# A change to a kernel

A Trainium2 kernel in raw Bass. Each change is traced through the code before it is run; then its result is given, and at the end why.

## The inputs

From the reference program:

~~~python
D_MODEL = 1024
BATCH = 1
SEQ = 128
DEPTH = 1
DEC_BATCH = 1
DEC_SEQ = 1024
PAST_LEN = 256
GRID_W = 64
MIX_WIDTH = D_MODEL
GM_HEADS = 4
GM_HEAD_DIM = 128
GM_WIDTH = GM_HEADS * GM_HEAD_DIM
GM_CHUNK = 128
DN_HEADS = 4
DN_HEAD_K = 128
DN_HEAD_V = 128
DN_WIDTH = DN_HEADS * DN_HEAD_V
DN_QKV = 2 * DN_HEADS * DN_HEAD_K + DN_HEADS * DN_HEAD_V
DN_DIRS = 2
DN_CHUNK = 64
DN_CONV = 3
ROPE_BASE = 10000.0
IN_COLS = 2 * GM_WIDTH + DN_QKV + DN_WIDTH + 2 * DN_DIRS * DN_HEADS
IN_SPLITS = (GM_WIDTH, 2 * GM_WIDTH, 2 * GM_WIDTH + DN_QKV, 2 * GM_WIDTH + DN_QKV + DN_WIDTH,
             2 * GM_WIDTH + DN_QKV + DN_WIDTH + DN_DIRS * DN_HEADS)
PEER_HEADS = 8
PEER_NKEYS = 128
PEER_N = PEER_NKEYS * PEER_NKEYS
PEER_DKEY = 256
PEER_TOPK = 16
PEER_BLOCK = 128
EPS = 1e-6
kernel_name = "hymba_gmlp_gdn_peer_diffusion_step"
~~~

The reference program's inputs, by name, type and shape:

~~~text
x_prompt: float32 [1, 128, 1024]
x_sample: float32 [1, 1024, 1024]
state_delta: float32 [1, 1, 2, 4, 128, 128]
c: float32 [1, 1024]
c_ctx: float32 [1024]
w_mod: float32 [1, 1024, 6144]
b_mod: float32 [1, 6144]
g_pre_mix: float32 [1, 1024]
g_post_mix: float32 [1, 1024]
g_pre_ffn: float32 [1, 1024]
g_post_ffn: float32 [1, 1024]
w_in: float32 [1, 1024, 3088]
w_out: float32 [1, 1024, 1024]
gm_ws: float32 [1, 4, 128, 128]
gm_bs: float32 [1, 4, 128]
dn_conv: float32 [1, 3, 1536]
dn_a_log: float32 [1, 2, 4]
dn_dt_bias: float32 [1, 2, 4]
dn_norm: float32 [1, 128]
peer_wq: float32 [1, 1024, 2048]
peer_keys: float32 [1, 8, 2, 128, 128]
peer_u: float32 [1, 16384, 1024]
peer_v: float32 [1, 16384, 1024]
~~~

## The kernel

This version passes the check below. Parts that the changes do not touch are left out, as marked.

~~~python
from contextlib import ExitStack
import concourse.bass as bass
import numpy as np
from concourse import mybir
ALU = mybir.AluOpType
ACT = mybir.ActivationFunctionType
F32 = mybir.dt.float32
F32R = mybir.dt.float32r
U32 = mybir.dt.uint32
AX = mybir.AxisListType
P = 128
D = 1024
KB = D // P
TILES = 9
T = TILES * P
TC = 384
NTC = T // TC
PICKED = 3
DENSE = TILES - PICKED
TD = DENSE * P
FIRST = PICKED * P
# ... lines 22 to 27 left out
STRIP = 32
STRIPS = P // STRIP
HEADS = 4
HW = HEADS * P
UNITS = 8
GROUPS = 2
# ... lines 34 to 36 left out
SLOTS = PH * TOPK
# ... lines 38 to 54 left out
class Stage:
    def __init__(self, core, name):
        self.core = core
        self.nc, self.name, self.stack = core.nc, name, ExitStack()
    def sb(self, name, shape, dt=F32):
        return self.stack.enter_context(self.nc.sbuf_tensor(f"{self.name}_{name}", shape, dt))
    def psum(self, name, shape, dt=F32):
        return self.stack.enter_context(self.nc.psum_tensor(f"{self.name}_{name}", shape, dt))
    def sem(self, name):
        self.core.sems.append(self.nc.alloc_semaphore(f"{self.name}_{name}"))
        return self.core.sems[-1]
# ... lines 66 to 73 left out
        self.engine, self.sem, self.n = engine, sem, 0
# ... lines 75 to 82 left out
        last = core.nc.tensor.matmul(bank[:, k * P:(k + 1) * P], col, core.ident[:], start=True, stop=True)
    return last
def stage_start(core, high, low):
    nc, dram = core.nc, core.dram
    BUFS, RING, CHUNK = 4, 4, 2 * P
# ... lines 88 to 90 left out
    with Stage(core, "start") as st:
# ... lines 92 to 105 left out
        cols = [st.psum(f"cols{i}", [P, 4, P]) for i in range(2)]
# ... lines 107 to 135 left out
        def _(pool):
# ... lines 137 to 139 left out
            link(nc.gpsimd.affine_select(out=core.ident[:], in_=core.ident[:], compare_op=ALU.not_equal, fill=1.0,
                                         base=0, pattern=[[-1, P]], channel_multiplier=1))
        @block.scalar
        def _(act):
            def columns_of(n):
                act.wait_ge(col_made, n + 1)
                some = msum[:].rearrange("p a k g -> p (a k) g")[:, 2 * n:2 * n + 2, :]
                src = cols[n % 2][:, 0:2, :].rearrange("p b (g r) -> p b g r", g=GROUPS)[:, :, :, 0]
# ... lines 148 to 226 left out
        def _(pe):
# ... lines 228 to 238 left out
            for n in range(NCH):
# ... lines 240 to 242 left out
                for k in range(KB):
                    strip = 32 * (k % 4)
# ... lines 245 to 261 left out
def stage_front(core, out, xh, xl):
    nc, dram = core.nc, core.dram
    TW = 264
# ... lines 265 to 267 left out
    QKV = 12
# ... lines 269 to 278 left out
    def user_before(u):
        return max([w for w in range(u) if set(slots[w]) & set(slots[u])], default=-1)
# ... lines 281 to 297 left out
    with Stage(core, "front") as st:
# ... lines 299 to 349 left out
        in_sem = {u: 0 if raw_of[u] == "both" else raw_of[u] for u in range(len(units))}
# ... lines 351 to 354 left out
        def _(sp):
            def load(u):
# ... lines 357 to 359 left out
                src = dram["w_tok"][f] if kind == "gv" else dram["w_feat"][{"qkv": 0, "z": QKV, "gu": QKV + HEADS}[kind] + f]
# ... lines 361 to 375 left out
        def _(pe):
            mm = nc.tensor.matmul
            def turn(f):
                pe.wait_ge(silu_done, f + 1)
                for part in range(3):
# ... lines 381 to 383 left out
                    for t in range(4 * part, min(4 * part + 4, TILES)):
                        at = t * P + (1 if t == 0 else 3)
# ... lines 386 to 396 left out
            def sums():
                pe.wait_ge(to_act, 2)
                for d in range(2):
                    for src_m, base in ((core.tri[:, d, :], 0), (core.ones[:], 128)):
                        dst = pg[:, base:base + TILES * UNITS].rearrange("p (t u) -> p t u", t=TILES)[:, :, 4 * d:4 * d + 4]
                        last = mm(dst, src_m, g[:, :, 4 * d:4 * d + 4], start=True, stop=True)
                last.then_inc(sums_done, 1)
            for i, (u, c) in enumerate(jobs):
# ... lines 405 to 410 left out
                for j in range(KB):
                    first, final = j == 0, j == KB - 1
                    if kind == "gv":
                        dst, cols = pf[i % 4][:, 0:TW], slice(c * P, (c + 1) * P)
# ... lines 415 to 417 left out
                    else:
                        dst, cols = pf[i % 4][:, 0:TC], slice(c * TC, (c + 1) * TC)
# ... lines 420 to 432 left out
        def _(act):
# ... lines 434 to 480 left out
            for i, (u, c) in enumerate(jobs):
# ... lines 482 to 486 left out
                src = pf[i % 4]
# ... lines 488 to 664 left out
def stage_scan(core, out):
# ... lines 666 to 681 left out
    index = {(n, kind, s): i for i, (n, where, kind, s) in enumerate(items)}
# ... lines 683 to 687 left out
    base = lambda n: 1 + 21 * n
# ... lines 689 to 713 left out
    with Stage(core, "scan") as st:
        both = lambda name: [st.sb(f"{name}{s}", S4) for s in range(2)]
# ... lines 716 to 719 left out
        B, attn, M, S = twice("B"), twice("attn"), twice("M"), twice("S")
        Z = [[st.sb(f"Z{s}{l}", S4) for l in range(1, LEVELS)] for s in range(2)]
        ek, kd, new = both("ek"), both("kd"), both("new")
# ... lines 723 to 732 left out
        bank = [[st.psum(f"b{s}{i}", S4) for i in range(3)] for s in range(2)]
# ... lines 734 to 746 left out
        def at(x, s, c):
# ... lines 748 to 756 left out
        half = lambda x, l, which: joined(x, l, which) if l >= 5 else x
# ... lines 758 to 852 left out
        def _(act):
            def read_item(i):
                n, where, kind, s = items[i]
                c, src = tiles[s][n], spare[i % 2]
# ... lines 857 to 887 left out
            for n in range(TILES):
# ... lines 889 to 896 left out
                for s in range(2):
                    act.wait_ge(pe_s[s], pe_w(n))
                    nc.scalar.activation(nW[s][:], bank[s][0][:], ACT.Copy, scale=-1.0).then_inc(act_s[s], 1)
# ... lines 900 to 908 left out
        def _(dve):
            def decayed(n, s):
                c = tiles[s][n]
                dve.wait_ge(read, index[(n, "g", s)] + 1)
# ... lines 913 to 939 left out
            for n in range(TILES):
                for l in range(1, LEVELS):
                    for s in range(2):
# ... lines 943 to 945 left out
                        nc.vector.tensor_tensor(r, r, joined(bank[s][2][:], l, 1 - s), ALU.subtract).then_inc(dve_s[s], 1)
                    for s in range(2):
                        if l < TOP:
                            dve.wait_ge(pe_s[s], pe_flip(n, l))
                            nc.vector.tensor_copy(joined(V[s][:], l, s), joined(bank[s][1][:], l, s)).then_inc(dve_s[s], 1)
# ... lines 951 to 955 left out
                for s in range(2):
                    c = tiles[s][n]
                    dve.wait_ge(pe_s[s], pe_u(n))
                    nc.vector.tensor_tensor(new[s][:], bank[s][1][:], wide(at(beta, s, c)), ALU.mult).then_inc(dve_s[s], 1)
                for s in range(2):
# ... lines 961 to 968 left out
                    nc.vector.tensor_tensor(osum[s][:], osum[s][:], bank[s][1][:], ALU.add).then_inc(dve_s[s], 1)
# ... lines 970 to 989 left out
        def _(pe):
            mm = nc.tensor.matmul
            def item(i):
                n, where, kind, s = items[i]
                c, dst = tiles[s][n], spare[i % 2]
# ... lines 995 to 1002 left out
                elif kind == "kk":
                    pe.wait_ge(read, index[(n, "k", s)] + 1)
                    for h in range(HEADS):
                        last = mm(dst[:, h, :], kT[s][:, h, :], kT[s][:, h, :], start=True, stop=True)
                elif kind == "kq":
                    pe.wait_ge(read, index[(n, "q", s)] + 1)
# ... lines 1009 to 1015 left out
                elif kind == "w":
                    j = 2 * (n - 1) + s
                    pe.wait_ge(w_in[s], 16 * n)
                    for kb in range(KB):
                        strip = 32 * (kb % 4)
                        last = mm(flat[strip:strip + GROUPS, 0:CHUNK], core.cact[:, kb, :], w[s][:, kb, :],
                                  start=(kb < 4), stop=(kb >= 4), tile_position=(0, strip))
                else:
                    pe.wait_ge(read, index[(n, "w", s)] + 1)
# ... lines 1025 to 1029 left out
            def turn(n):
# ... lines 1031 to 1043 left out
            for n in range(TILES):
# ... lines 1045 to 1089 left out
                for s in range(2):
# ... lines 1091 to 1094 left out
                    pe.wait_ge(dve_s[s], dve_n(s, n, "new"))
# ... lines 1096 to 1101 left out
def stage_back(core, xh, xl):
    nc, dram = core.nc, core.dram
    with Stage(core, "back") as st:
# ... lines 1105 to 1120 left out
        py = [st.psum(f"py{i}", [P, 2, HW]) for i in range(2)]
# ... lines 1122 to 1184 left out
        def _(pool):
            for t in STEPS:
                if 0 <= t - 2 < PICKED:
                    pool.wait_ge(h_act, 4 * (t - 1))
                    pool.wait_ge(h_dve, 4 * (t - 1))
                    pool.dma_start(dram["first"][t - 2], h[:].rearrange("p k c -> p (k c)")).then_inc(first_out, 16)
# ... lines 1191 to 1199 left out
            pool.wait_ge(first_out, 16 * PICKED)
        @block.scalar
        def _(act):
# ... lines 1203 to 1220 left out
            def high_cat(t):
# ... lines 1222 to 1225 left out
                nc.scalar.activation(ch[t % 2][:], cat[:], ACT.Copy).then_inc(cat_high, 1)
            square_o(0)
            root_o(0)
            for g in range(GROUPS):
                act.wait_ge(gate_spread, g + 1)
                nc.scalar.activation(gate[:, g, :], py[g][:].rearrange("p a b -> p (a b)"), ACT.Copy).then_inc(gate_read, 1)
            for k in range(KB):
                act.wait_ge(wo_in[k % 4], 16 * (k // 4 + 1))
                nc.scalar.activation(woh[:, k, :], raw[k % 4], ACT.Copy).then_inc(wo_high, 1)
# ... lines 1235 to 1239 left out
            for t in STEPS:
# ... lines 1241 to 1250 left out
                if inside(t - 2):
                    act.wait_ge(h_act, 4 * (t - 1))
                    act.wait_ge(h_dve, 4 * (t - 1))
                    nc.scalar.activation(xh[:, :, cols_of(t - 2)], h[:], ACT.Copy).then_inc(x_high, 1)
# ... lines 1255 to 1340 left out
        def _(pe):
# ... lines 1342 to 1349 left out
            def project(t):
# ... lines 1351 to 1355 left out
                for k in range(KB):
                    if t == 0:
                        pe.wait_ge(wo_low, k + 1)
                    for half in range(2):
                        dst, c = py[t % 2][:, half, :], slice(half * HW, (half + 1) * HW)
# ... lines 1361 to 1384 left out
def stage_queries(core, xh, xl):
# ... lines 1386 to 1390 left out
    with Stage(core, "query") as st:
# ... lines 1392 to 1416 left out
        def _(sp):
            for n in range(WN):
# ... lines 1419 to 1421 left out
                if n == 1:
                    sp.dma_start(keys[:], dram["peer_keys"]).then_inc(keys_in, 16)
                    for g in range(PICKED):
                        sp.dma_start(h0[:, g, :], dram["first"][g]).then_inc(first_in, 16)
            sp.wait_ge(rows_made, 2 * PICKED)
# ... lines 1427 to 1439 left out
        def _(act):
            def high(n):
# ... lines 1442 to 1444 left out
                nc.scalar.activation(wh[n % 2][:], w[n % 2][:], ACT.Copy).then_inc(w_high, 1)
# ... lines 1446 to 1448 left out
            for g in range(GR):
                if g > 0:
                    act.wait_ge(s_made, TILES * g)
                for b in range(GH):
                    for c in range(NTC):
                        act.wait_ge(q_made, i + 1)
                        nc.scalar.activation(q[:, b, c * TC:(c + 1) * TC], pq[i % 4][:, 0:TC], ACT.Copy).then_inc(q_read, 1)
# ... lines 1456 to 1458 left out
                if g == 0:
                    for n in range(2 * PICKED):
                        act.wait_ge(rows_turned, n + 1)
                        nc.scalar.activation(rows[:, n // 2, n % 2, :], ps[n % 4][:], ACT.Copy).then_inc(rows_made, 1)
# ... lines 1463 to 1481 left out
        def _(pe):
            mm = nc.tensor.matmul
            i = 0
            for g in range(GR):
                for b in range(GH):
# ... lines 1487 to 1489 left out
                    for c in range(NTC):
                        if i >= 4:
                            pe.wait_ge(q_read, i - 3)
                        cols = slice(c * TC, (c + 1) * TC)
                        dst = pq[i % 4][:, 0:TC]
# ... lines 1495 to 1500 left out
                if g == 0:
                    pe.wait_ge(first_in, 16 * PICKED)
# ... lines 1503 to 1509 left out
                if g == 0:
                    pe.wait_ge(keys_in, 16)
                    pe.wait_ge(rows_made, 2 * PICKED)
# ... lines 1513 to 1520 left out
class Ahead:
    def __init__(self, core, st, ring, raws, first, xh, xl):
        self.nc, self.dram, self.ring, self.first, self.xh, self.xl = core.nc, core.dram, ring, first, xh, xl
# ... lines 1524 to 1533 left out
    def load(self, queue, n, at):
# ... lines 1535 to 1537 left out
        queue.dma_start(self.Ur[i][:], self.dram["peer_u"][n + self.first]).then_inc(self.u_in[i], 16)
    def store(self, sp, n):
        for c in range(NTU):
            sp.wait_ge(self.gelu_done, NTU * n + (c + 1 + NTU))
            sp.dma_start(self.dram["acts"][n + self.first][:, chunk(c)], self.act[c][:, 0:width(c)]).then_inc(self.act_out[c], 16)
    def high(self, act, n, at):
# ... lines 1544 to 1546 left out
        self.nc.scalar.activation(self.Uh[slot][:], self.Ur[i][:], ACT.Copy).then_inc(self.u_high, 1)
    def gelu(self, act, n, chunks=range(NTU)):
        for c in chunks:
            act.wait_ge(self.u_made, NTU * n + (c + 1 + NTU * self.ring))
            act.wait_ge(self.act_out[c], 16 * (n + 1))
            self.nc.scalar.activation(self.act[c][:, 0:width(c)], self.pu[c][:, 0:width(c)], ACT.Gelu_apprx_tanh).then_inc(self.gelu_done, 1)
# ... lines 1553 to 1557 left out
    def products(self, pe, n, at, c, half=None):
        slot = at % self.ring
        mm = self.nc.tensor.matmul
        if half in (None, 0):
            pe.wait_ge(self.u_split, n + 2)
            pe.wait_ge(self.gelu_done, NTU * n + (c + 1))
        cols = slice(FIRST + chunk(c).start, FIRST + chunk(c).stop)
        dst = self.pu[c][:, 0:width(c)]
# ... lines 1566 to 1569 left out
        if half in (None, 1):
# ... lines 1571 to 1588 left out
def stage_topk(core, xh, xl):
    nc, dram = core.nc, core.dram
    K = TOPK
    HP = 2 * PH
    A = TOPK_AHEAD
    with Stage(core, "topk") as st:
# ... lines 1595 to 1609 left out
        iota = st.sb("iota", [P, K])
# ... lines 1611 to 1617 left out
        iota_done = st.sem("iota_done")
# ... lines 1619 to 1638 left out
        def _(pool):
            nc.gpsimd.iota(iota[:], [[1, K]], base=0, channel_multiplier=0, allow_small_or_imprecise_dtypes=True)\
                .then_inc(iota_done, 1)
# ... lines 1642 to 1645 left out
        def _(dve):
# ... lines 1647 to 1728 left out
            dve.wait_ge(iota_done, 1)
# ... lines 1730 to 1732 left out
        def _(act):
            def slots(t):
                act.wait_ge(turned, t + 2)
                nc.scalar.activation(core.slotT[:, :, bass.ts(t, P)], pt[:], ACT.Copy).then_inc(turned_read, 1)
# ... lines 1737 to 1759 left out
        def _(pe):
            def first(t):
# ... lines 1762 to 1767 left out
            def turn(t):
                pe.wait_ge(tile_done, t + 1)
                pe.wait_ge(turned_read, t + 1)
                nc.tensor.transpose(pt[:, 0, :], gate[:].rearrange("p h k -> p (h k)"), core.ident[:])
                for half in range(2):
                    last = nc.tensor.transpose(pt[:, 1 + half, :], num[:, half], core.ident[:])
# ... lines 1774 to 1776 left out
            first(0)
            with pe.Fori(0, TILES - 1) as t:
                others(t)
                first(t + 1)
                turn(t)
            others(TILES - 1)
            turn(TILES - 1)
def stage_gates(core, xh, xl, picked, dots, idxU):
    nc, dram = core.nc, core.dram
    TG = 4
    RING = 4
    HALF = P // 2
    BANKS = P // TG
# ... lines 1790 to 1796 left out
    with Stage(core, "gates") as st:
        iota = st.sb("iota", [P, P])
# ... lines 1799 to 1802 left out
        DOT_EVERY = DENSE * BANKS // GATE_DOTS
# ... lines 1804 to 1808 left out
        pg = [st.psum(f"pg{i}", [P, TG, P]) for i in range(RING)]
        RAWS = 2 - A % 2
        ahead = Ahead(core, st, R, RAWS, TILES * TOPK_AHEAD, xh, xl)
        iota_done = st.sem("iota_done")
# ... lines 1813 to 1816 left out
        kept = st.sem("kept")
        block = st.block()
        @block.gpsimd
        def _(pool):
            nc.gpsimd.iota(iota[:], [[1, P]], base=0, channel_multiplier=0, allow_small_or_imprecise_dtypes=True)\
                .then_inc(iota_done, 1)
# ... lines 1823 to 1829 left out
            pool.wait_ge(idx_made, PICKED)
            for n in range(2):
                u_rows(n)
            for t in range(DENSE):
                for b in range(BANKS):
                    if b in LOW_AT:
                        ahead.load(pool, t * A + (LOW_AT.index(b) + RAWS), LOW_AT.index(b))
                    if dot_after(t, b) and dot_of(t, b) + 2 < GATE_DOTS:
                        u_rows(dot_of(t, b) + 2)
            for n in range(RAWS, max(EXTRA, RAWS)):
                ahead.load(pool, DENSE * A + n, n)
            for i in range(RAWS):
                pool.wait_ge(ahead.u_in[i], 16 * ((DENSE * A + max(EXTRA, RAWS) - i + RAWS - 1) // RAWS))
        @block.vector
        def _(dve):
            ahead.begin(dve=dve)
            dve.wait_ge(iota_done, 1)
            nc.vector.scalar_tensor_tensor(out=picked[:, 1, :], in0=core.slotT[:, 1, 0:FIRST], scalar=float(P),
                                           in1=core.slotT[:, 2, 0:FIRST], op0=ALU.mult, op1=ALU.add).then_inc(kept, 1)
            nc.vector.tensor_copy(picked[:, 0, :], core.slotT[:, 0, 0:FIRST]).then_inc(kept, 1)
            dve.wait_ge(idx_turned, 1)
            for g in range(PICKED):
                nc.vector.tensor_copy(idxU[:, g, :], ahead.pu[0][:, g * P:(g + 1) * P]).then_inc(idx_made, 1)
            dve.wait_ge(row_in, 16)
            def dot(n):
                dve.wait_ge(ug_in[n % 2], 16 * (n // 2 + 1))
                nc.vector.scalar_tensor_tensor(out=ug[n % 2][:], in0=ug[n % 2][:], scalar=1.0, in1=row[:], op0=ALU.mult, op1=ALU.mult,
                                               accum_out=dots[:, 0, n:n + 1]).then_inc(dotted, 1)
            for t in range(DENSE):
                for b in range(BANKS):
                    if b in LOW_AT:
                        ahead.low(dve, t * A + LOW_AT.index(b), LOW_AT.index(b))
# ... lines 1862 to 1864 left out
                    nc.vector.tensor_tensor(one[i][:], iota[:].unsqueeze(1).to_broadcast([P, TG, P]), four, ALU.is_equal)
                    for j in range(TG):
                        slot = lambda which: core.slotT[:, which, bass.ds(t * P + (FIRST + b * TG + j), 1)]
                        last = nc.vector.tensor_scalar(scaled[i][:, j, :], iota[:], slot(1), slot(0), ALU.is_equal, ALU.mult)
# ... lines 1869 to 1871 left out
            for j in range(EXTRA):
                ahead.low(dve, DENSE * A + j, j)
        @block.tensor
        def _(pe):
            ahead.begin(pe=pe)
            pe.sem_inc(used, RING)
            pe.wait_ge(kept, 1)
            for g in range(PICKED):
                last = nc.tensor.transpose(ahead.pu[0][:, g * P:(g + 1) * P], picked[:, 1, g * P:(g + 1) * P], core.ident[:])
            last.then_inc(idx_turned, 1)
            pe.wait_ge(idx_made, PICKED)
            with pe.Fori(0, DENSE) as t:
                for b in range(BANKS):
# ... lines 1885 to 1890 left out
                    if b in UNIT_AT:
                        u = UNIT_AT.index(b)
                        n = u // (2 * NTU)
                        ahead.products(pe, t * A + n, n, u // 2 % NTU, u % 2)
            for j in range(EXTRA):
                for c in range(NTU):
                    ahead.products(pe, DENSE * A + j, j, c)
        @block.scalar
        def _(act):
# ... lines 1900 to 1904 left out
            with act.Fori(0, DENSE) as t:
                for b in range(BANKS):
                    if b % (BANKS // 2) == 0:
                        act.wait_ge(g_out[b // (BANKS // 2)], 16 * PARTS * (t + 1))
                    half, at = b // (BANKS // 2), b % (BANKS // 2) * TG
                    act.wait_ge(used, t * BANKS + (b + 1 + RING))
                    nc.scalar.activation(G[half][:, :, at:at + TG], pg[b % RING][:].rearrange("p t i -> p i t"), ACT.Copy)\
                        .then_inc(read, 1)
                    if b in HIGH_AT:
                        n = HIGH_AT.index(b) + 1
# ... lines 1915 to 1919 left out
            for j in range(EXTRA):
                if j + 1 < EXTRA:
                    ahead.high(act, DENSE * A + j + 1, j + 1)
                ahead.gelu(act, DENSE * A + j)
        def store_half(queue, t, half):
            queue.wait_ge(read, t * BANKS + ((half + 1) * (BANKS // 2) + RING))
            for part in range(0, P, P // PARTS):
                some = slice(part, part + P // PARTS)
                dst = dram["gates"][some, :, bass.ds(t * P + half * HALF, HALF)].rearrange("a b t -> b a t")
                queue.dma_start(dst, G[half][:, some, :]).then_inc(g_out[half], 16)
        @block.sync
        def _(sp):
            def tile(t):
                for n in range(A):
                    ahead.store(sp, t * A + n)
                    if n == (A - 1) // 2 - A % 2:
                        store_half(sp, t, 0)
                store_half(sp, t, 1)
            sp.dma_start(row[:], dram["rows"][:, 0:D]).then_inc(row_in, 16)
            with sp.Fori(0, DENSE) as t:
                tile(t)
            for j in range(EXTRA):
                ahead.store(sp, DENSE * A + j)
            ahead.stored(sp, DENSE * A + EXTRA)
            for i in range(2):
                sp.wait_ge(g_out[i], 16 * PARTS * (DENSE + 1))
# ... lines 1946 to 1952 stand in the diff
    LATE = PICKED * SLOTS - EARLY_DOTS
    COEF_AT = {1: 13, 2: 32}
    FROM = EARLY_DOTS // SLOTS
    row = {g: y[:, g, :] for g in range(FROM, PICKED)}
    buffers = [y[:, FROM - 1, :]]
    buffer = lambda g, j: rows_of[g % VRING][:, j, :]
    def groups_of(s):
        first = (s - 1) * RATE
        return [(g, (g - first + 1) * NY // RATE) for g in range(first, first + RATE) if 0 <= g < GROUPS_G]
    def dots_of(s):
# ... lines 1963 to 1970 stand in the diff
        twice = lambda name, shape: [[st.sb(f"{name}{i}{j}", shape) for j in range(2)] for i in range(2)]
        Vr, C, G = twice("Vr", [P, D]), twice("C", [P, TD]), two("G", [P, TD], F32)
        Vh, Vl = four(xh, 0, D), four(xl, 0, D)
# ... lines 1974 to 1996 stand in the diff
        def _(sp):
            def load(s, p):
                for j in range(2):
                    if s >= 2:
                        sp.wait_ge(v_split, 2 * (s - 2) + (j + 1))
                    sp.dma_start(Vr[p][j][:], dram["peer_v"][2 * s + j]).then_inc(v_in[p][j], 16)
                for j in range(2):
                    if s >= 2:
                        sp.wait_ge(c_split, 2 * (s - 2) + (j + 1))
                    sp.dma_start(C[p][j][:], dram["acts"][2 * s + j]).then_inc(c_in[p][j], 16)
                    if s >= 1:
                        sp.wait_ge(gated, 2 * (s - 1) + (j + 1))
# ... lines 2009 to 2011 left out
            for s in range(PAIRS):
                load(s, s % 2)
        @block.gpsimd
        def _(pool):
            def gate(s, p):
                for j in range(2):
                    pool.wait_ge(c_in[p][j], 32 * (s // 2 + 1))
                    nc.gpsimd.tensor_tensor(C[p][j][:], C[p][j][:], G[j][:], ALU.mult).then_inc(gated, 1)
            def rows(g):
                if g >= VRING:
                    pool.wait_ge(acc_made, g - VRING + 1)
                for j in range(STRIPS):
# ... lines 2024 to 2031 stand in the diff
                    pool.wait_ge(dotted, n - len(ug) + 1)
                which = idxU[:, m // SLOTS, m % SLOTS:m % SLOTS + 1]
                pool.indirect_dma_start(ug[i], None, dram["peer_u_rows"], bass.IndirectOffsetOnAxis(which, 0)).then_inc(ug_in[i], 16)
            for s in range(2):
                gate(s, s)
            for n in range(len(ug)):
                u_rows(n)
            for s in range(PAIRS):
                def fetch(r):
                    for i, n in enumerate(dots_of(s)):
                        if 2 * i + 1 == r and n + len(ug) < LATE:
                            u_rows(n + len(ug))
                for r in range(NY):
                    fetch(r)
                    if r == 3 and s + 2 < PAIRS:
                        gate(s + 2, s % 2)
                    for i, (g, at) in enumerate(groups_of(s + 1)):
                        if r + 1 == at:
                            rows(g)
        @block.scalar
        def _(act):
            def high(s, p):
                if not is_(s, 0, 1):
                    act.wait_ge(v_made, NY * (s - 1))
                for j in range(2):
                    act.wait_ge(v_in[p][j], 16 * (s // 2 + 1))
                    nc.scalar.activation(Vh[p][j], Vr[p][j][:], ACT.Copy).then_inc(v_high, 1)
                    act.wait_ge(gated, 2 * s + (j + 1))
# ... lines 2060 to 2074 stand in the diff
                        for i in range(2):
                            nc.scalar.activation(y[:, g // STRIP, i * YC:(i + 1) * YC], acc[i][:], ACT.Copy).then_inc(acc_read, 1)
        @block.vector
        def _(dve):
            def low_v(s, p, j):
                dve.wait_ge(v_high, 2 * s + (j + 1))
                nc.vector.tensor_tensor(Vl[p][j], Vr[p][j][:], Vh[p][j].bitcast(F32), ALU.subtract).then_inc(v_split, 1)
            def low_c(s, p, j):
                dve.wait_ge(c_high, 2 * s + (j + 1))
                nc.vector.tensor_tensor(Cl[p][j], C[p][j][:], Ch[p][j].bitcast(F32), ALU.subtract).then_inc(c_split, 1)
            def lows(s, p):
# ... lines 2086 to 2148 stand in the diff
            def use(s, p):
# ... lines 2150 to 2175 stand in the diff
    nc, dram = core.nc, core.dram
    PAIRS = (P - first) // 2
    NY = DENSE * 2
    YC = D // 2
    RING = 6
    TASKS, PER = EARLY_DOTS - GATE_DOTS, EARLY_RATE
    def user_before(r):
        return r - RING if r >= RING else max(q for q in range(NY) if q % RING == r) - NY
    with Stage(core, "experts") as st:
        two = lambda name, shape, dt: [st.sb(f"{name}{i}", shape, dt) for i in range(2)]
        Ur, Uh, Ul = two("Ur", [P, KB, P], F32), two("Uh", [P, KB, P], F32R), two("Ul", [P, KB, P], F32R)
        Vr, Vh, Vl = two("Vr", [P, D], F32), two("Vh", [P, D], F32R), two("Vl", [P, D], F32R)
        G = two("G", [P, TD], F32)
# ... lines 2189 to 2191 left out
        ug = [y[:, g, :] for g in range(PICKED)] + [st.sb(f"ug{i}", [P, D])[:] for i in range(2)]
# ... lines 2193 to 2195 left out
        Ch = [xh[:, 0:DENSE, i * P:(i + 1) * P] for i in range(3)]
        Cl = [xl[:, 0:DENSE, i * P:(i + 1) * P] for i in range(3)]
        by_tile = lambda c: tmp[c][:, 0:width(c)].rearrange("p (t c) -> p t c", c=P)
        tiles_of = lambda c: slice(chunk(c).start // P, chunk(c).stop // P)
        pu = [st.psum(f"pu{c}", [P, 512]) for c in range(NTU)]
        pv = [st.psum(f"pv{i}", [P, YC]) for i in range(RING)]
# ... lines 2202 to 2206 left out
        v_made, y_added, y_zero = st.sem("v_made"), st.sem("y_added"), st.sem("y_zero")
        block = st.block()
        def run(engine, step):
            step(-1, 1)
            step(0, 0)
            with engine.Fori(0, (PAIRS - 4) // 2) as i:
                step(2 * i + 1, 1)
                step(2 * i + 2, 0)
            step(PAIRS - 3, 1)
            step(PAIRS - 2, 0)
            step(PAIRS - 1, 1)
        def is_(s, *values):
            return isinstance(s, int) and s in values
# ... lines 2220 to 2222 left out
        def _(sp):
            def load(b, j, what, fresh=False):
                if what == "u":
                    if not fresh:
                        sp.wait_ge(u_split, b - 1)
                    sp.dma_start(Ur[j][:], dram["peer_u"][b + first]).then_inc(u_in[j], 16)
                elif what == "v":
                    if not fresh:
                        sp.wait_ge(v_split, b - 1)
                    sp.dma_start(Vr[j][:], dram["peer_v"][b + first]).then_inc(v_in[j], 16)
                else:
                    if not fresh:
                        sp.wait_ge(gated, NTU * (b - 1))
                    sp.dma_start(G[j][:], dram["gates"][b + first]).then_inc(g_in[j], 16)
# ... lines 2237 to 2240 left out
            def step(s, parity):
                if is_(s, PAIRS - 1):
                    return
                for j in range(2):
                    load(2 * s + 2 + j, j, "v", is_(s, -1))
                if is_(s, PAIRS - 2):
# ... lines 2247 to 2261 left out
        def _(act):
            def high_u(b, j, s):
                act.wait_ge(u_in[j], 16 * (s + 1))
                if not is_(b, 0, 1):
                    act.wait_ge(u_made, NTU * (b - 1))
                nc.scalar.activation(Uh[j][:], Ur[j][:], ACT.Copy).then_inc(u_high, 1)
            def coefficients(b, j, s, parity):
                def high(c):
                    act.wait_ge(gated, NTU * b + (c + 1))
                    nc.scalar.activation(Ch[slot(parity, j)][:, tiles_of(c), :], by_tile(c), ACT.Copy).then_inc(c_high, 1)
                if j == 0 and not is_(s, -1, 0):
                    act.wait_ge(v_made, NY * s)
                if j == 1 and not is_(s, -1):
                    act.wait_ge(v_made, NY * (s + 1))
                for c in range(NTU):
                    act.wait_ge(u_made, NTU * b + (c + 1))
                    if not is_(b, 0):
                        act.wait_ge(c_split, NTU * (b - 1) + (c + 1))
                    nc.scalar.activation(tmp[c][:, 0:width(c)], pu[c][:, 0:width(c)], ACT.Gelu_apprx_tanh).then_inc(gelu_done, 1)
# ... lines 2281 to 2285 left out
            def step(s, parity):
                if is_(s, PAIRS - 1):
                    return
                coefficients(2 * s + 2, 0, s, parity)
                if not is_(s, PAIRS - 2):
                    high_u(2 * s + 4, 0, s + 2)
                if not is_(s, -1):
                    act.wait_ge(v_made, NY * (s + 1))
                for j in range(2):
                    act.wait_ge(v_in[j], 16 * (s + 2))
                    nc.scalar.activation(Vh[j][:], Vr[j][:], ACT.Copy).then_inc(v_high, 1)
                coefficients(2 * s + 3, 1, s, parity)
                if not is_(s, PAIRS - 2):
# ... lines 2299 to 2301 left out
        def _(dve):
# ... lines 2303 to 2306 left out
            def coefficients(b, j, s, parity):
                def low(c):
                    dve.wait_ge(c_high, NTU * b + (c + 1))
                    i, ts = slot(parity, j), tiles_of(c)
                    sub(Cl[i][:, ts, :], by_tile(c), Ch[i][:, ts, :]).then_inc(c_split, 1)
# ... lines 2312 to 2322 left out
            nc.vector.memset(y[:, PICKED:TILES, :], 0.0).then_inc(y_zero, 1)
            dve.wait_ge(row_in, 16)
            made = [0]
            def dots_now(upto):
                while made[0] < min(upto, TASKS):
# ... lines 2328 to 2330 left out
                    nc.vector.scalar_tensor_tensor(out=ug[i], in0=ug[i], scalar=1.0, in1=row[:, g, :], op0=ALU.mult, op1=ALU.mult,
                                                   accum_out=dots[:, g, k:k + 1]).then_inc(dotted, 1)
                    made[0] += 1
            def step(s, parity):
# ... lines 2335 to 2339 left out
                if not is_(s, PAIRS - 1):
# ... lines 2341 to 2343 left out
                if not is_(s, -1):
                    for r in range(NY):
                        if r == 2 and s <= PAIRS - 2:
                            low_u(2 * s + 3, 1)
                        if r == 4 and s <= PAIRS - 3:
                            low_u(2 * s + 4, 0)
                        dve.wait_ge(v_made, NY * s + (r + 1))
                        if not is_(s, 0):
                            dve.wait_ge(y_added, NY * (s - 1) + (r + 1))
                        dst = y[:, r // 2 + PICKED, (r % 2) * YC:(r % 2 + 1) * YC]
                        nc.vector.tensor_tensor(dst, dst, pv[r % RING][:], ALU.add).then_inc(y_added, 1)
                        if r % 2 == 1:
                            share(2 + (r + 1) * 7 // NY)
                if is_(s, PAIRS - 1):
                    return
                for j in range(2):
                    dve.wait_ge(v_high, 2 * s + (3 + j))
                    sub(Vl[j][:], Vr[j][:], Vh[j][:]).then_inc(v_split, 1)
# ... lines 2362 to 2371 left out
        def _(pe):
            mm = nc.tensor.matmul
            def products_u(b, j):
                pe.wait_ge(u_split, b + 1)
                for c in range(NTU):
                    if not is_(b, 0):
                        pe.wait_ge(gelu_done, NTU * (b - 1) + (c + 1))
                    cols = slice(FIRST + chunk(c).start, FIRST + chunk(c).stop)
# ... lines 2380 to 2384 left out
            def products_v(s, parity):
                pe.wait_ge(c_split, 2 * NTU * s + 2 * NTU)
                pe.wait_ge(v_split, 2 * s + 2)
                for r in range(NY):
                    if not (is_(s, 0) and r < RING):
                        pe.wait_ge(y_added, NY * s + (user_before(r) + 1))
                    t, cols = r // 2, slice((r % 2) * YC, (r % 2 + 1) * YC)
# ... lines 2392 to 2396 left out
                    last.then_inc(v_made, 1)
# ... lines 2398 to 2405 left out
def stage_final(core, y):
    nc, dram = core.nc, core.dram
    RING = 4
    with Stage(core, "final") as st:
# ... lines 2410 to 2436 left out
        def _(act):
# ... lines 2438 to 2442 left out
            for g in range(GROUPS):
                act.wait_ge(gate_spread, g + 1)
                nc.scalar.activation(gate[:, g, :], pg[g][:], ACT.Copy).then_inc(gate_read, 1)
# ... lines 2446 to 2476 left out
def build(nc, dram):
# ... lines 2478 to 2482 left out
    dram["gates"] = nc.dram_tensor("gates", (P, P, TD), F32).ap()
    dram["acts"] = nc.dram_tensor("acts", (P, P, TD), F32).ap()
    dram["first"] = nc.dram_tensor("first", (PICKED, P, D), F32).ap()
    dram["rows"] = nc.dram_tensor("rows", (P, PICKED * D), F32).ap()
    with ExitStack() as stack:
        core = Core(nc, dram, stack)
        core.ident = core.keep("ident", [P, P])
        core.ones = core.keep("ones", [P, P])
        core.tri = core.keep("tri", [P, 2, P])
        core.shift_cols = core.keep("shift_cols", [P, 2, KB, GROUPS])
        core.scale_cols = core.keep("scale_cols", [P, 2, KB, GROUPS])
        core.gate_cols = core.keep("gate_cols", [P, 2, KB, GROUPS])
        core.cact = core.keep("cact", [P, KB, GROUPS])
# ... lines 2496 to 2506 left out
        with Stage(core, "peer") as pr:
# ... lines 2508 to 2513 left out
            dots = pr.sb("dots", [P, PICKED, SLOTS])
# ... lines 2515 to 2524 left out
def constants():
# ... lines 2526 to 2529 left out
    for l in range(LEVELS):
        b = 1 << l
        same = (i[:, None] // (2 * b)) == (i[None, :] // (2 * b))
        first = (i[:, None] // b) % 2 == 0
# ... lines 2534 to 2543 left out
def lay_out(i):
    a = {k: np.asarray(v) for k, v in i.items()}
    blocks = lambda w: w.reshape(-1, P, w.shape[-1]).transpose(1, 0, 2)
    cols = lambda v: v.reshape(-1, P).T
# ... lines 2548 to 2590 left out
~~~

## The check

Each version is built for the chip and then run in the instruction-level simulator with its race detector on. The run must end, and the outputs must be finite and agree with the reference within bounds. A version can fail by a data race, a semaphore race, a deadlock, NaN or inf, wrong values, a read of memory that it has not written, or a refusal by the build. The simulator fills memory that was never written with NaN and refuses most reads of bytes that still belong to an earlier tile. The race detector takes semaphore waits and drains, with what follows from them, as order. Queue order serves between TensorE's matmuls and transposes, except in the row-tile case below; on another engine it does not order a compute instruction's write after an earlier compute instruction's read, whatever the distance. It also counts as data races, when nothing orders them, two engines on one PSUM bank and 32-partition quadrant, reads included; two matmuls from different row tiles of one tiling mode into one bank and quadrant; and two Pool instructions in which different Q7 cores both read or both write the same 16 partitions, the cores being counted from each operand's start partition. A wait on an engine's compute instruction covers its earlier compute instructions. Most reads of SBUF or PSUM bytes last written under another tensor's name are refused, padding included.

## Change 1, to the kernel above

~~~diff
--- before.py
+++ after.py
@@ -1946,7 +1946,12 @@
 def stage_stored(core, xh, xl, y, blocks, picked, idx, dots, idxU):
     nc, dram = core.nc, core.dram
     PAIRS = blocks // 2
-    NY, YC, RING = DENSE * 2, D // 2, 5
+    NY, YC, RING = DENSE * 2, D // 2, 3
+    KEPT = range(2, NY, 4)
+    MOVED = [r for r in range(NY) if r not in KEPT]
+    NM = len(MOVED)
+    assert NM % RING == 0
+    BATCH = 4
     GROUPS_G = STRIP * PICKED
     VRING = 2
     RATE = 2
@@ -1963,8 +1968,10 @@
         return [n for n in range(s * LATE_RATE, (s + 1) * LATE_RATE) if n < LATE]
     def token(g, j):
         return g // STRIP * P + j * STRIP + g % STRIP
-    def user_before(r):
-        return r - RING if r >= RING else max(q for q in range(NY) if q % RING == r) - NY
+    def bank(r):
+        return kept[KEPT.index(r)] if r in KEPT else pv[MOVED.index(r) % RING]
+    def added_before(s, r):
+        return NM * s + (MOVED.index(r) + 1 - RING)
     with Stage(core, "stored") as st:
         two = lambda name, shape, dt: [st.sb(f"{name}{i}", shape, dt) for i in range(2)]
         four = lambda part, at, w: [[part[:, at + 2 * i + j, 0:w] for j in range(2)] for i in range(2)]
@@ -1974,23 +1981,27 @@
         Ch, Cl = four(xh, 4, TD), four(xl, 4, TD)
         rows_of = [st.sb(f"rows{i}", [P, STRIPS, D]) for i in range(VRING)]
         pv = [st.psum(f"pv{i}", [P, YC]) for i in range(RING)]
+        kept = [st.psum(f"kept{i}", [P, YC]) for i in range(len(KEPT))]
         acc = [st.psum(f"acc{i}", [P, YC]) for i in range(2)]
-        iota = st.sb("iota", [P, STRIP])
         coef = st.sb("coef", [P, FIRST])
         ug = buffers + [st.sb(f"ug{i}", [P, D])[:] for i in range(2)]
-        turn = st.psum("turn", [P, P])
+        turn = pv[RING - 1][:, 0:P]
+        TURN_AT = MOVED[RING - 2]
         ug_in = [st.sem(f"ug_in{i}") for i in range(len(ug))]
         dotted, row_in = st.sem("dotted"), st.sem("row_in")
-        only = [st.sb(f"only{i}", [P, STRIPS, STRIP]) for i in range(2)]
+        spread = [st.sb(f"spread{i}", [P, (BATCH * STRIPS + 1) * STRIP]) for i in range(2)]
         vg_in = [st.sem(f"vg_in{i}") for i in range(VRING)]
         dots_turned = st.sem("dots_turned")
-        iota_done, act0_done, coef_done = st.sem("iota_done"), st.sem("act0_done"), st.sem("coef_done")
-        only_made, acc_made, acc_read = st.sem("only_made"), st.sem("acc_made"), st.sem("acc_read")
+        spread_zero, act0_done, coef_done = st.sem("spread_zero"), st.sem("act0_done"), st.sem("coef_done")
+        spread_made, acc_made, acc_read = st.sem("spread_made"), st.sem("acc_made"), st.sem("acc_read")
         v_in = [[st.sem(f"v_in{i}{j}") for j in range(2)] for i in range(2)]
         c_in = [[st.sem(f"c_in{i}{j}") for j in range(2)] for i in range(2)]
         gated, c_high, v_high, c_split, v_split = (st.sem(n) for n in ("gated", "c_high", "v_high", "c_split", "v_split"))
         v_made, y_added = st.sem("v_made"), st.sem("y_added")
         block = st.block()
+        def column(g, j):
+            at = (g % BATCH * STRIPS + j + 1) * STRIP - 1 - g % STRIP
+            return spread[g // BATCH % 2][:, at:at + STRIP]
         def is_(s, *values):
             return isinstance(s, int) and s in values
         @block.sync
@@ -2024,8 +2035,8 @@
                     n = token(g, j)
                     pool.indirect_dma_start(buffer(g, j), None, dram["peer_v"].rearrange("a b d -> (a b) d"),
                                             bass.IndirectOffsetOnAxis(idx[:, n:n + 1], 0)).then_inc(vg_in[g % VRING], 16)
-            nc.gpsimd.iota(iota[:], [[1, STRIP]], base=0, channel_multiplier=0, allow_small_or_imprecise_dtypes=True)\
-                .then_inc(iota_done, 1)
+            for i in range(2):
+                nc.gpsimd.memset(spread[i][:], 0.0).then_inc(spread_zero, 1)
             def u_rows(n):
                 i, m = n % len(ug), n + EARLY_DOTS
                 if n >= len(ug):
@@ -2060,15 +2071,29 @@
                     nc.scalar.activation(Ch[p][j], C[p][j][:], ACT.Copy).then_inc(c_high, 1)
             def gelu(g):
                 act.wait_ge(dots_turned, g + 1)
-                nc.scalar.activation(coef[:, g * P:(g + 1) * P], turn[:], ACT.Gelu_apprx_tanh).then_inc(act0_done, 1)
+                nc.scalar.activation(coef[:, g * P:(g + 1) * P], turn, ACT.Gelu_apprx_tanh).then_inc(act0_done, 1)
+            def spread_out(b):
+                first = b * BATCH
+                act.wait_ge(coef_done, first // STRIP + 1)
+                if b >= 2:
+                    act.wait_ge(acc_made, (b - 1) * BATCH)
+                n = token(first, 0)
+                src = coef[:, n // P * P:(n // P + 1) * P].rearrange("p (j i) -> p i j", j=STRIPS)[:, n % P:n % P + BATCH, :]
+                dst = spread[b % 2][:].rearrange("p (g j i) -> p g j i", j=1, i=STRIP)
+                dst = dst[:, 0:BATCH * STRIPS, 0, STRIP - 1].rearrange("p (g j) -> p g j", j=STRIPS)
+                nc.scalar.activation(dst, src, ACT.Copy).then_inc(spread_made, 1)
             gelu(0)
             high(0, 0)
+            act.wait_ge(spread_zero, 2)
+            spread_out(0)
             for s in range(PAIRS):
                 for g in COEF_AT:
                     if s == COEF_AT[g]:
                         gelu(g)
                 if s + 1 < PAIRS:
                     high(s + 1, (s + 1) % 2)
+                if s > 0 and s % (BATCH // RATE) == 0 and s // (BATCH // RATE) < GROUPS_G // BATCH:
+                    spread_out(s // (BATCH // RATE))
                 for g, at in groups_of(s):
                     if g % STRIP == STRIP - 1:
                         act.wait_ge(acc_made, g + 1)
@@ -2086,63 +2111,49 @@
                 for j in range(2):
                     low_v(s, p, j)
                     low_c(s, p, j)
-            def only_of(g):
-                if g >= 2:
-                    dve.wait_ge(acc_made, g - 1)
-                for j in range(STRIPS):
-                    n, i = token(g, j), g % STRIP
-                    last = nc.vector.tensor_scalar(only[g % 2][:, j, :], iota[:], iota[:, i:i + 1], coef[:, n:n + 1],
-                                                   ALU.is_equal, ALU.mult)
-                last.then_inc(only_made, 1)
             def add(s, p):
                 for r in range(NY):
-                    dve.wait_ge(v_made, NY * s + (r + 1))
-                    if s > 0:
-                        dve.wait_ge(y_added, NY * (s - 1) + (r + 1))
-                    dst = y[:, r // 2 + PICKED, (r % 2) * YC:(r % 2 + 1) * YC]
-                    nc.vector.tensor_tensor(dst, dst, pv[r % RING][:], ALU.add).then_inc(y_added, 1)
+                    if r in MOVED or s + 1 == PAIRS:
+                        dve.wait_ge(v_made, NY * s + (r + 1))
+                        if s > 0 and r in MOVED:
+                            dve.wait_ge(y_added, NM * (s - 1) + (MOVED.index(r) + 1))
+                        dst = y[:, r // 2 + PICKED, (r % 2) * YC:(r % 2 + 1) * YC]
+                        nc.vector.tensor_tensor(dst, dst, bank(r)[:], ALU.add).then_inc(y_added, 1)
                     if s + 1 < PAIRS:
                         if r in (1, 6):
                             low_v(s + 1, 1 - p, r // 6)
                         if r in (4, 9):
                             low_c(s + 1, 1 - p, r // 9)
-                    if r == 2 and s in COEF_AT.values():
+                    if r == MOVED[RING] and s in COEF_AT.values():
                         weigh([g for g in COEF_AT if COEF_AT[g] == s][0])
-                    for g, at in groups_of(s):
-                        if r + 1 == min(at + 1, NY) and g + 2 < GROUPS_G:
-                            only_of(g + 2)
                     if r % 2 == 1 and r // 2 < len(dots_of(s)):
                         dot(dots_of(s)[r // 2])
             def weigh(g):
                 dve.wait_ge(act0_done, g + 1)
                 some = coef[:, g * P:(g + 1) * P]
                 nc.vector.tensor_tensor(some, some, picked[:, 0, g * P:(g + 1) * P], ALU.mult).then_inc(coef_done, 1)
-                dve.wait_ge(coef_done, g + 1)
             def dot(n):
                 i, m = n % len(ug), n + EARLY_DOTS
                 dve.wait_ge(ug_in[i], 16 * (n // len(ug) + 1))
                 nc.vector.scalar_tensor_tensor(out=ug[i], in0=ug[i], scalar=1.0, in1=row[m // SLOTS], op0=ALU.mult, op1=ALU.mult,
                                                accum_out=dots[:, m // SLOTS, m % SLOTS:m % SLOTS + 1]).then_inc(dotted, 1)
             lows(0, 0)
-            dve.wait_ge(iota_done, 1)
             dve.wait_ge(row_in, 16 * len(row))
             weigh(0)
-            only_of(0)
-            only_of(1)
             for s in range(PAIRS):
                 add(s, s % 2)
         @block.tensor
         def _(pe):
             mm = nc.tensor.matmul
             def gathered_products(g):
-                pe.wait_ge(only_made, g + 1)
+                pe.wait_ge(spread_made, g // BATCH + 1)
                 pe.wait_ge(vg_in[g % VRING], 16 * STRIPS * (g // VRING + 1))
                 if g > 0 and g % STRIP == 0:
                     pe.wait_ge(acc_read, g // STRIP * 2)
                 for half in range(2):
                     for j in range(STRIPS):
                         strip = slice(j * STRIP, (j + 1) * STRIP)
-                        last = mm(acc[half][strip, :], only[g % 2][:, j, :], buffer(g, j)[:, half * YC:(half + 1) * YC],
+                        last = mm(acc[half][strip, :], column(g, j), buffer(g, j)[:, half * YC:(half + 1) * YC],
                                   start=(g % STRIP == 0), stop=(g % STRIP == STRIP - 1), tile_position=(0, j * STRIP),
                                   skip_group_check=True)
                 last.then_inc(acc_made, 1)
@@ -2150,26 +2161,30 @@
                 pe.wait_ge(c_split, 2 * s + 2)
                 pe.wait_ge(v_split, 2 * s + 2)
                 for r in range(NY):
-                    if not (is_(s, 0) and r < RING):
-                        pe.wait_ge(y_added, NY * s + (user_before(r) + 1))
+                    if r in MOVED and added_before(s, r) > 0:
+                        pe.wait_ge(y_added, added_before(s, r))
+                    if r == MOVED[RING - 1] and turned_at(s) is not None:
+                        pe.wait_ge(act0_done, turned_at(s) + 1)
+                    new, end = (s == 0, s + 1 == PAIRS) if r in KEPT else (True, True)
                     t, cols = slice(r // 2 * P, (r // 2 + 1) * P), slice((r % 2) * YC, (r % 2 + 1) * YC)
                     for j in range(2):
-                        mm(pv[r % RING][:], Ch[p][j][:, t], Vh[p][j][:, cols], start=(j == 0), stop=False)
-                        mm(pv[r % RING][:], Ch[p][j][:, t], Vl[p][j][:, cols], start=False, stop=False)
-                        last = mm(pv[r % RING][:], Cl[p][j][:, t], Vh[p][j][:, cols], start=False, stop=(j == 1))
+                        mm(bank(r)[:], Ch[p][j][:, t], Vh[p][j][:, cols], start=(new and j == 0), stop=False)
+                        mm(bank(r)[:], Ch[p][j][:, t], Vl[p][j][:, cols], start=False, stop=False)
+                        last = mm(bank(r)[:], Cl[p][j][:, t], Vh[p][j][:, cols], start=False, stop=(end and j == 1))
                     last.then_inc(v_made, 1)
-                    for g in COEF_AT:
-                        if s == COEF_AT[g] and r == 0:
-                            turn_dots(g)
+                    if r == TURN_AT and s in COEF_AT.values():
+                        turn_dots(turned_at(s), s)
                     for g, at in groups_of(s):
                         if r + 1 == at:
                             gathered_products(g)
-            def turn_dots(g):
+            def turned_at(s):
+                return 0 if s == 0 else next((g for g in COEF_AT if COEF_AT[g] == s), None)
+            def turn_dots(g, s):
                 if g > 0:
                     pe.wait_ge(dotted, (g + 1) * SLOTS - EARLY_DOTS)
-                    pe.wait_ge(act0_done, g)
-                nc.tensor.transpose(turn[:], dots[:, g, :], core.ident[:]).then_inc(dots_turned, 1)
-            turn_dots(0)
+                    pe.wait_ge(y_added, added_before(s, MOVED[RING - 1]))
+                nc.tensor.transpose(turn, dots[:, g, :], core.ident[:]).then_inc(dots_turned, 1)
+            turn_dots(0, 0)
             for s in range(PAIRS):
                 use(s, s % 2)
 def stage_experts(core, xh, xl, y, first, picked, idx, dots, idxU):
~~~

### Trace

1. Hunks in order.
 - Constants: `RING` goes 5 to 3; `KEPT` = {2, 6, 10}; `MOVED` = [0,1,3,4,5,7,8,9,11]; `NM` = 9; `BATCH` = 4.
 - Helpers: `user_before` goes; `bank(r)` and `added_before(s, r)` come.
 - Tensors: three `kept` banks; `turn` becomes a view of `pv[2]`; `iota` and `only` go; two `spread` tensors of [128, 544] come. Semaphores become `spread_zero` and `spread_made`; `column(g, j)` is new.
 - Pool: two memsets replace the iota.
 - ACT: `spread_out(b)`, called once before the loop and then at even `s`.
 - DVE: `only_of` and its waits go; `add` skips kept rows except in the last pair; `weigh` moves to r = 4 and loses its wait on `coef_done`.
 - PE: `gathered_products` uses `column` and `spread_made`; `use` has new waits, new start/stop and a moved `turn_dots`.

2. PSUM space: `pv` 3 + `kept` 3 + `acc` 2 = 8 tensors of 512 fp32, which is eight banks; before it was 5 + 2 + 1 = 8. It fits. In SBUF, `spread` adds 4352 bytes, while `iota` (128) and `only` (1024) go, so growth is 3200 bytes. The total depends on lines left out.

3. Does `column` deliver the coefficient in the right column? The value for (q = g % 4, j) is written at index (4q+j)*32+31. The slice starts at (4q+j+1)*32-1-i with i = g % 32, so the value sits at offset i. The next value, at (4q+j+1)*32+31, lies beyond the slice end, and the previous one, at (4q+j)*32-1, lies before its start. For g = 3, j = 3 the slice is [508, 540), within 544. The source `"p (j i) -> p i j"` yields j*32+i for i from `first % 32`, which matches `token`. Addressing holds.

4. Are the remaining bytes of `spread` written first? Pool memsets both tensors, and `act.wait_ge(spread_zero, 2)` precedes `spread_out(0)`. PE waits `spread_made` ≥ g//4+1, which follows ACT and hence the memsets. No unwritten read arises.

5. Reuse of `spread`: batch b overwrites batch b-2, whose last group is 4b-5; `act.wait_ge(acc_made, (b - 1) * BATCH)` asks for 4b-4 completed groups, which is exact. For b = 2 that is 4, groups 0 to 3.

6. Can `spread_out` hang? Batch b is issued at s = 2b, and its first group 4b is consumed at s = 2b+1. The tight place is s = 32: `spread_out(16)` waits `coef_done` ≥ 3, which DVE's `weigh(2)` gives at s = 32, r = 4. That in turn needs `gelu(2)` and `high(33)`, both ahead of `spread_out(16)` in ACT's program. PE needs batch 16 only at s = 33. For batch 8 at s = 16, `weigh(1)` came at s = 13. Batch 0 waits on `weigh(0)`, which needs `gelu(0)` and `high(0, 0)`, both issued earlier. No cycle appears.

7. The removed wait `dve.wait_ge(coef_done, g + 1)` protected DVE's own `only_of` reads of `coef`. That reader is gone; ACT, the new reader, waits on `coef_done` itself.

8. `turn` inside `pv[2]`. At s = 13, after r = 1, `turn_dots(1, 13)` waits `y_added` ≥ `added_before(13, 3)` = 117 = 9*13, so every moved add of pairs 0 to 12 is done, r = 11 (the last user of `pv[2]`) included. PE then waits `act0_done` ≥ 2 before r = 3 writes `pv[2]`. At s = 0 the same wait asks for 1. ACT's read is bracketed on both sides, and DVE's later read follows PE's `v_made`. The dots wait comes one row later than before, when DVE can have done no fewer dots.

9. Kept accumulation. `start` is true only at s = 0, j = 0 and `stop` only in the last pair. Each kept group has its own 2 KiB bank, so no other `first_mm` reaches its bits; the Trainium skill's PSUM page says such a clear covers the bank holding the output across the quadrants written. DVE reads a kept bank only when s + 1 == PAIRS, after `v_made` of that row. This is sound.

10. The ring of `pv` in an ordinary pair. DVE adds moved rows only, so pair s takes `y_added` from 9s to 9s+9, one count per `MOVED` index. PE at r = 7 (index 5, `pv[2]`) waits 9s + 6 - 3 = 9s+3: counts for r = 0, 1, 3. The third is r = 3, the previous user of `pv[2]`. Correct. At r = 0 the wait is 9s-2, which covers index 6 (r = 8, `pv[0]`) of pair s-1. Correct also.

11. The same ring in the last pair, L = PAIRS - 1. Here `if r in MOVED or s + 1 == PAIRS` lets kept rows through, and each of them also runs `.then_inc(y_added, 1)`. DVE's order is r = 0, 1, 2, 3, 4, ..., so counts are: r = 0 gives 9L+1, r = 1 gives 9L+2, r = 2 (kept) gives 9L+3, r = 3 gives 9L+4. PE still uses `return NM * s + (MOVED.index(r) + 1 - RING)`. At r = 7 it waits for 9L+3, which the add of kept row 2 satisfies. The previous reader of `pv[2]`, the add of r = 3, is the fourth increment and is not covered.

12. Does another line order that read before the r = 7 matmuls? In `use`, `c_split` and `v_split` are waited on only at entry; `act0_done` at r = 3 applies only to s in {0, 13, 32} and concerns ACT. `gathered_products` waits on `spread_made`, `vg_in` and `acc_read`, which come from ACT and DMA. In pair L, ACT has no later `high`, and DVE's low parts are skipped. The matmul at r = 7 therefore writes `pv[2]` with nothing ordering it after DVE's read for r = 3.

13. Further rows of pair L:
 - r = 8 (`pv[0]`, index 6) waits 9L+4; its previous reader r = 4 is the fifth increment.
 - r = 9 (`pv[1]`) waits 9L+5, while r = 5 gives 9L+6.
 - r = 11 (`pv[2]`) waits 9L+6, while r = 7 is the eighth add (r = 6 being kept) and gives 9L+8.

 The rows r = 4 and r = 5 wait 9L+1 and 9L+2, still right because no kept add precedes them. So the first uncovered access is at r = 7.

14. Could it be met as something else? DVE may usually have finished by then, since PE runs r = 4, 5 and 6 in between, so values may well come out right. Time does not order the accesses, though, and PE writing a bank that DVE reads is also a bank conflict. The semaphore has one incrementing engine in program order, so no semaphore race is seen, and every wait is reachable (the last pair produces more counts, not fewer).

15. Weighing: the spread layout, the shared `turn` bank and the kept groups all close. The fault is the count of `y_added` in the last pair, where kept adds are counted but `added_before` assumes moved rows only. It stands in fully printed code and exists on every schedule as a missing order. The forecast is a data race on `pv[2]` in the final pair, between the matmul of r = 7 and DVE's add of r = 3.

Verdict before the run: it fails with a data race (chance of passing: 6 in 100).

### Result

The version failed with a data race.

~~~text
PsumBankConflict: PSUM bank conflict (core 0): DVE READ(stored_pv2) and the earlier PE WRITE(stored_pv2) both use PSUM bank 2, partitions 0-31, and nothing orders them: the earlier instruction is PE instruction #18462 and engine DVE is only synchronized with PE instructions through #18443.
Prior Instruction I-30425 :  PE Matmult wait:S[stored_y_added]>=444 out=[dt.float32@stored_pv2_set:[[512, 128], [1, 512]]] in=[dt.float32r@peer_xh_set+2816:[[9216, 128], [1, 512]], dt.float32r@peer_xh_set+7296:[[9216, 128], [1, 128]]] start_tensor_calc=True stop_tensor_calc=False tile_size=(128, 128) tile_position=(0, 0) 
Current Instruction I-25314 : DVE TensorTensor wait:S[stored_y_added]>=435 out=[dt.float32@peer_y_set+4608:[[9216, 128], [1, 512]]] in=[dt.float32@peer_y_set+4608:[[9216, 128], [1, 512]], dt.float32@stored_pv2_set:[[512, 128], [1, 512]]] op=AluOpType.add  update:S[stored_y_added]++1
~~~

## Trying a fix

Step 11 found this fault. With L = 49, PE's wait for 444 is 9L+3 at r = 7, while DVE's wait for 435 marks its add of r = 3, which gives 445. Counting kept adds in `added_before` also mends r = 8, 9 and 11.

~~~diff
--- before.py
+++ after.py
@@ -1972,5 +1972,6 @@
         return kept[KEPT.index(r)] if r in KEPT else pv[MOVED.index(r) % RING]
     def added_before(s, r):
-        return NM * s + (MOVED.index(r) + 1 - RING)
+        at = MOVED.index(r) - RING
+        return NM * s + (MOVED[at] if s + 1 == PAIRS and at >= 0 else at) + 1
     with Stage(core, "stored") as st:
         two = lambda name, shape, dt: [st.sb(f"{name}{i}", shape, dt) for i in range(2)]
~~~

In the last pair the waits at r = 7, 8, 9 and 11 become 9L+4, 9L+5, 9L+6 and 9L+8, exactly the adds of r = 3, 4, 5 and 7. Each of those adds needs only products of earlier rows, so no cycle arises. Earlier pairs and the waits around `turn` keep their counts, and no memory is added. The remaining risk is a later fault that the stopped run had not reached, which seems small. Chance of passing: 93 in 100.

The patched version passed the check.

The pass confirms that ring waits counting kept adds on the last trip close the race, and that the closing waits can be met; the patched version was not run on a chip. The patch cures the fault: each corrected wait names exactly the previous user's add, so no needed overlap and no part of the change is given up. No other printed use of `added_before` needs mending.

## Why change 1 failed

The deciding rule is semaphore arithmetic in the code: a wait for a count orders PE after a particular add only if the count is at least the one that this add itself gives, with every increment before it counted. Before the change every row was added and counted in every pair, so `NY * s + (user_before(r) + 1)` named the right add.

A chip could be harmed: nothing keeps the matmul from overwriting a sum not yet read. By the PSUM page of the Trainium skill, a TensorE write and a VectorE read in one bank and quadrant at the same time also raise `PSUM_COLLISION`.

The trace in hindsight. Step 11 decided it. Step 13 holds too: rows 8, 9 and 11 waited one, one and two counts short.

Step 14's "DVE may usually have finished by then" did not hold in this run: the message calls the PE write the earlier access and has DVE synchronized only through #18443.

The pass of the patched version fits the closings of steps 3 to 10 on the spread layout, the shared `turn` bank and the kept groups. Step 2 left the SBUF total to lines left out; the patched version builds with it.

To carry over. When a change makes one loop skip some rows and add them only on the last trip, recount every semaphore those rows increment on that trip against the formula the waiting engine uses. Each count that the formula leaves out lets a ring wait pass one add too early.
